# FFN weight-sum loads moved from the sync queue to the GpSimd queue, with a reordered first-FFN vector sequence and mixer scalar sequence

A Trainium2 kernel in raw Bass, reviewed for correctness before it was run.

## The reference

~~~python
import jax, jax.numpy as jnp
from jax import lax
import numpy as np
D_MODEL = 1024
BATCH = 1
SEQ = 256
DEPTH = 2
N_GROUPS = 4
FOURIER_WIDTH = 512
FOURIER_GROUP = FOURIER_WIDTH // N_GROUPS
CONV_WIDTH = 512
CONV_K = 3
POOL_WIDTH = 512
POOL_GROUP = POOL_WIDTH // N_GROUPS
POOL_WINDOWS = (2, 4, 8, 16)
OUT_GROUP = D_MODEL // N_GROUPS
N_BRANCHES = 3
D_FF = 2816
EPS = 1e-6
OFF_F = 0
OFF_B = OFF_F + FOURIER_WIDTH
OFF_C = OFF_B + CONV_WIDTH
OFF_V = OFF_C + CONV_WIDTH
OFF_P = OFF_V + CONV_WIDTH
OFF_G = OFF_P + POOL_WIDTH
IN_WIDTH = OFF_G + N_BRANCHES * D_MODEL
def rmsnorm(x, g):
    xf = x.astype(jnp.float32)
    y = xf * lax.rsqrt(jnp.mean(xf * xf, axis=-1, keepdims=True) + EPS)
    return (y * g.astype(jnp.float32)).astype(x.dtype)
def swiglu(h, w1, w3, w2):
    return (jax.nn.silu(h @ w1) * (h @ w3)) @ w2
def fourier_mix(u, w_map):
    b, s, _ = u.shape
    ug = u.reshape(b, s, N_GROUPS, FOURIER_GROUP).astype(jnp.float32)
    f = jnp.fft.fftn(ug, axes=(1, 3), norm="ortho").real.astype(u.dtype)
    y = jnp.einsum("bsgc,gcd->bsgd", f, w_map)
    return y.reshape(b, s, D_MODEL)
def short_conv(bg, cg, v, w_conv, w_out):
    z = cg * v
    zp = jnp.pad(z, ((0, 0), (1, 1), (0, 0)))
    conv = w_conv[0] * zp[:, :-2] + w_conv[1] * zp[:, 1:-1] + w_conv[2] * zp[:, 2:]
    return (bg * conv) @ w_out
def pool_mix(u, w_map, scale):
    s = u.shape[1]
    t = jnp.arange(s, dtype=jnp.float32)
    outs = []
    for i, w in enumerate(POOL_WINDOWS):
        half = w // 2
        ug = u[..., i * POOL_GROUP:(i + 1) * POOL_GROUP].astype(jnp.float32)
        cs = jnp.pad(jnp.cumsum(ug, axis=1), ((0, 0), (1, 0), (0, 0)))
        padded = jnp.pad(cs, ((0, 0), (half, half), (0, 0)), mode="edge")
        win = padded[:, w:w + s] - padded[:, :s]
        count = jnp.minimum(t + half, float(s)) - jnp.maximum(t - half, 0.0)
        pooled = win / count[None, :, None] - ug
        outs.append(pooled.astype(u.dtype) @ w_map[i])
    return jnp.concatenate(outs, axis=-1) * scale
def first_inputs(seed: int = 0) -> dict:
    key = jax.random.key(seed)
    ks = jax.random.split(key, 20)
    f32 = jnp.float32
    def nrm(k, shape, fan_in):
        return jax.random.normal(k, shape, f32) * (fan_in ** -0.5)
    def gain(k, shape):
        return 1.0 + 0.02 * jax.random.normal(k, shape, f32)
    L, D = DEPTH, D_MODEL
    return {
        "x": jax.random.normal(ks[0], (BATCH, SEQ, D), f32),
        "g_ffn1": gain(ks[1], (L, D)),
        "w1_a": nrm(ks[2], (L, D, D_FF), D),
        "w3_a": nrm(ks[3], (L, D, D_FF), D),
        "w2_a": nrm(ks[4], (L, D_FF, D), D_FF),
        "g_mix": gain(ks[5], (L, D)),
        "w_in": nrm(ks[6], (L, D, IN_WIDTH), D),
        "w_fourier": nrm(ks[7], (L, N_GROUPS, FOURIER_GROUP, OUT_GROUP), FOURIER_GROUP),
        "w_conv": nrm(ks[8], (L, CONV_K, CONV_WIDTH), CONV_K),
        "w_conv_out": nrm(ks[9], (L, CONV_WIDTH, D), CONV_WIDTH),
        "w_pool": nrm(ks[10], (L, N_GROUPS, POOL_GROUP, OUT_GROUP), POOL_GROUP),
        "pool_scale": gain(ks[11], (L, D)),
        "w_o": nrm(ks[12], (L, D, D), D),
        "g_ffn2": gain(ks[13], (L, D)),
        "w1_b": nrm(ks[14], (L, D, D_FF), D),
        "w3_b": nrm(ks[15], (L, D, D_FF), D),
        "w2_b": nrm(ks[16], (L, D_FF, D), D_FF),
        "g_final": gain(ks[17], (D,)),
    }
def first_block(x, g_ffn1, w1_a, w3_a, w2_a, g_mix, w_in, w_fourier, w_conv, w_conv_out,
              w_pool, pool_scale, w_o, g_ffn2, w1_b, w3_b, w2_b, g_final):
    b, s, d = x.shape
    for l in range(DEPTH):
        h = rmsnorm(x, g_ffn1[l])
        x = x + 0.5 * swiglu(h, w1_a[l], w3_a[l], w2_a[l])
        h = rmsnorm(x, g_mix[l])
        p = h @ w_in[l]
        gates = jax.nn.sigmoid(p[..., OFF_G:].astype(jnp.float32)).astype(x.dtype)
        gates = gates.reshape(b, s, N_BRANCHES, d)
        y_f = fourier_mix(p[..., OFF_F:OFF_B], w_fourier[l])
        y_c = short_conv(p[..., OFF_B:OFF_C], p[..., OFF_C:OFF_V], p[..., OFF_V:OFF_P],
                         w_conv[l], w_conv_out[l])
        y_p = pool_mix(p[..., OFF_P:OFF_G], w_pool[l], pool_scale[l])
        merged = gates[:, :, 0] * y_f + gates[:, :, 1] * y_c + gates[:, :, 2] * y_p
        x = x + merged @ w_o[l]
        h = rmsnorm(x, g_ffn2[l])
        x = x + 0.5 * swiglu(h, w1_b[l], w3_b[l], w2_b[l])
    return rmsnorm(x, g_final)
SWA_HEADS = 8
SWA_KV_HEADS = 2
SWA_HEAD_DIM = 64
SWA_WINDOW = 128
SWA_BLOCK = 128
ROPE_THETA = 10000.0
GLA_HEADS = 4
GLA_DK = D_MODEL // 2 // GLA_HEADS
GLA_DV = D_MODEL // GLA_HEADS
GLA_GATE_RANK = 16
GLA_TAU = 16.0
GLA_CHUNK = 64
SWA_Q_W = SWA_HEADS * SWA_HEAD_DIM
SWA_KV_W = SWA_KV_HEADS * SWA_HEAD_DIM
GLA_K_W = GLA_HEADS * GLA_DK
GLA_V_W = GLA_HEADS * GLA_DV
IN_SPLITS = (SWA_Q_W, SWA_KV_W, SWA_KV_W, GLA_K_W, GLA_K_W, GLA_V_W, GLA_V_W, GLA_GATE_RANK, D_MODEL, D_MODEL)
IN_COLS = sum(IN_SPLITS)
def rmsnorm_2(x, g):
    xf = x.astype(jnp.float32)
    y = xf * lax.rsqrt(jnp.mean(xf * xf, axis=-1, keepdims=True) + EPS)
    return (y * g.astype(jnp.float32)).astype(x.dtype)
def swiglu_2(h, w_gate, w_up, w_down):
    return (jax.nn.silu(h @ w_gate) * (h @ w_up)) @ w_down
def split_cols(z, sizes):
    idx = np.cumsum(np.array(sizes))[:-1].tolist()
    return jnp.split(z, idx, axis=-1)
def rope_tables(T):
    inv_freq = ROPE_THETA ** (-jnp.arange(0, SWA_HEAD_DIM, 2, dtype=jnp.float32) / SWA_HEAD_DIM)
    ang = jnp.arange(T, dtype=jnp.float32)[:, None] * inv_freq[None, :]
    return jnp.cos(ang), jnp.sin(ang)
def apply_rope(x, cos, sin):
    x1, x2 = jnp.split(x, 2, axis=-1)
    c = cos[None, :, None, :]
    s = sin[None, :, None, :]
    return jnp.concatenate([x1 * c - x2 * s, x2 * c + x1 * s], axis=-1)
def swa_attention(q, k, v, q_gain, k_gain, sinks, cos, sin):
    B, T = q.shape[0], q.shape[1]
    G = SWA_HEADS // SWA_KV_HEADS
    nb = T // SWA_BLOCK
    q = apply_rope(rmsnorm_2(q, q_gain).astype(jnp.float32), cos, sin)
    k = apply_rope(rmsnorm_2(k, k_gain).astype(jnp.float32), cos, sin)
    v = v.astype(jnp.float32)
    q = q.reshape(B, nb, SWA_BLOCK, SWA_KV_HEADS, G, SWA_HEAD_DIM)
    k = k.reshape(B, nb, SWA_BLOCK, SWA_KV_HEADS, SWA_HEAD_DIM)
    v = v.reshape(B, nb, SWA_BLOCK, SWA_KV_HEADS, SWA_HEAD_DIM)
    def band(t):
        prev = jnp.pad(t[:, :-1], ((0, 0), (1, 0), (0, 0), (0, 0), (0, 0)))
        return jnp.concatenate([prev, t], axis=2)
    kb, vb = band(k), band(v)
    s = jnp.einsum('bnqhgd,bnkhd->bnhgqk', q, kb) * (SWA_HEAD_DIM ** -0.5)
    i = jnp.arange(SWA_BLOCK)[:, None]
    j = jnp.arange(2 * SWA_BLOCK)[None, :]
    rel = i + SWA_BLOCK - j
    blk = jnp.arange(nb)[:, None, None]
    valid = (rel >= 0) & (rel < SWA_WINDOW) & ((blk > 0) | (j >= SWA_BLOCK))
    s = jnp.where(valid[None, :, None, None], s, -jnp.inf)
    sink = sinks.astype(jnp.float32).reshape(1, 1, SWA_KV_HEADS, G, 1, 1)
    m = jnp.maximum(jnp.max(s, axis=-1, keepdims=True), sink)
    p = jnp.exp(s - m)
    denom = jnp.sum(p, axis=-1, keepdims=True) + jnp.exp(sink - m)
    o = jnp.einsum('bnhgqk,bnkhd->bnqhgd', p / denom, vb)
    return o.reshape(B, T, SWA_Q_W)
def gla_attention(q, k, v, log_a):
    B, T = q.shape[0], q.shape[1]
    nc = T // GLA_CHUNK
    def chunks(t, d):
        return t.astype(jnp.float32).reshape(B, nc, GLA_CHUNK, GLA_HEADS, d).transpose(1, 0, 3, 2, 4)
    qc = chunks(q, GLA_DK) * (GLA_DK ** -0.5)
    kc = chunks(k, GLA_DK)
    vc = chunks(v, GLA_DV)
    gc = chunks(log_a, GLA_DK)
    causal = jnp.tril(jnp.ones((GLA_CHUNK, GLA_CHUNK), dtype=bool))[:, :, None]
    def step(S, inp):
        qi, ki, vi, gi = inp
        b = jnp.cumsum(gi, axis=-2)
        b_last = b[:, :, -1:, :]
        o_inter = jnp.einsum('bhtc,bhcv->bhtv', qi * jnp.exp(b), S)
        diff = b[:, :, :, None, :] - b[:, :, None, :, :]
        decay = jnp.exp(jnp.where(causal, diff, -jnp.inf))
        attn = jnp.einsum('bhtsc,bhsc->bhts', qi[:, :, :, None, :] * decay, ki)
        o_intra = jnp.einsum('bhts,bhsv->bhtv', attn, vi)
        S = jnp.exp(b_last[:, :, 0, :])[..., None] * S + jnp.einsum('bhsc,bhsv->bhcv', ki * jnp.exp(b_last - b), vi)
        return S, o_inter + o_intra
    S0 = jnp.zeros((B, GLA_HEADS, GLA_DK, GLA_DV), jnp.float32)
    _, o = lax.scan(step, S0, (qc, kc, vc, gc))
    return o.transpose(1, 0, 3, 2, 4).reshape(B, T, GLA_HEADS, GLA_DV)
def second_inputs(seed: int = 0) -> dict:
    key = jax.random.key(seed)
    ks = jax.random.split(key, 24)
    L, D = DEPTH, D_MODEL
    def w(k, shape, fan_in):
        return jax.random.normal(k, shape, jnp.float32) * (fan_in ** -0.5)
    def gain(k, shape):
        return 1.0 + 0.02 * jax.random.normal(k, shape, jnp.float32)
    return {
        "x": jax.random.normal(ks[0], (BATCH, SEQ, D), jnp.float32),
        "ffn1_norm": gain(ks[1], (L, D)),
        "ffn1_w_gate": w(ks[2], (L, D, D_FF), D),
        "ffn1_w_up": w(ks[3], (L, D, D_FF), D),
        "ffn1_w_down": w(ks[4], (L, D_FF, D), D_FF),
        "mix_norm": gain(ks[5], (L, D)),
        "w_in": w(ks[6], (L, D, IN_COLS), D),
        "swa_q_norm": gain(ks[7], (L, SWA_HEAD_DIM)),
        "swa_k_norm": gain(ks[8], (L, SWA_HEAD_DIM)),
        "swa_sinks": 0.5 * jax.random.normal(ks[9], (L, SWA_HEADS), jnp.float32),
        "gla_w_gate": w(ks[10], (L, GLA_GATE_RANK, GLA_K_W), GLA_GATE_RANK),
        "gla_gate_bias": 0.1 * jax.random.normal(ks[11], (L, GLA_K_W), jnp.float32),
        "gla_out_norm": gain(ks[12], (L, GLA_V_W)),
        "w_proj_a": w(ks[13], (L, SWA_Q_W, D), SWA_Q_W),
        "w_proj_b": w(ks[14], (L, GLA_V_W, D), GLA_V_W),
        "w_out": w(ks[15], (L, D, D), D),
        "ffn2_norm": gain(ks[16], (L, D)),
        "ffn2_w_gate": w(ks[17], (L, D, D_FF), D),
        "ffn2_w_up": w(ks[18], (L, D, D_FF), D),
        "ffn2_w_down": w(ks[19], (L, D_FF, D), D_FF),
    }
def second_block(x, ffn1_norm, ffn1_w_gate, ffn1_w_up, ffn1_w_down, mix_norm, w_in,
              swa_q_norm, swa_k_norm, swa_sinks, gla_w_gate, gla_gate_bias, gla_out_norm,
              w_proj_a, w_proj_b, w_out, ffn2_norm, ffn2_w_gate, ffn2_w_up, ffn2_w_down):
    B, T = x.shape[0], x.shape[1]
    cos, sin = rope_tables(T)
    for l in range(DEPTH):
        h = rmsnorm_2(x, ffn1_norm[l])
        x = x + 0.5 * swiglu_2(h, ffn1_w_gate[l], ffn1_w_up[l], ffn1_w_down[l])
        h = rmsnorm_2(x, mix_norm[l])
        z = h @ w_in[l]
        q_a, k_a, v_a, q_b, k_b, v_b, r_b, g_lr, gate_a, gate_b = split_cols(z, IN_SPLITS)
        o_a = swa_attention(q_a.reshape(B, T, SWA_HEADS, SWA_HEAD_DIM),
                            k_a.reshape(B, T, SWA_KV_HEADS, SWA_HEAD_DIM),
                            v_a.reshape(B, T, SWA_KV_HEADS, SWA_HEAD_DIM),
                            swa_q_norm[l], swa_k_norm[l], swa_sinks[l], cos, sin).astype(x.dtype)
        log_a = jax.nn.log_sigmoid((g_lr @ gla_w_gate[l] + gla_gate_bias[l]).astype(jnp.float32)) / GLA_TAU
        o_b = gla_attention(q_b.reshape(B, T, GLA_HEADS, GLA_DK),
                            k_b.reshape(B, T, GLA_HEADS, GLA_DK),
                            v_b.reshape(B, T, GLA_HEADS, GLA_DV),
                            log_a.reshape(B, T, GLA_HEADS, GLA_DK))
        o_b = rmsnorm_2(o_b, gla_out_norm[l].reshape(GLA_HEADS, GLA_DV)).reshape(B, T, GLA_V_W).astype(x.dtype)
        o_b = o_b * jax.nn.silu(r_b)
        y_a = o_a @ w_proj_a[l]
        y_b = o_b @ w_proj_b[l]
        merged = jax.nn.sigmoid(gate_a) * y_a + jax.nn.sigmoid(gate_b) * y_b
        x = x + merged @ w_out[l]
        h = rmsnorm_2(x, ffn2_norm[l])
        x = x + 0.5 * swiglu_2(h, ffn2_w_gate[l], ffn2_w_up[l], ffn2_w_down[l])
    return x
def setup_inputs(seed=0):
    out = dict(first_inputs(seed))
    for name, value in second_inputs(seed + 1).items():
        if name != "x":
            out[name + "_2"] = value
    return out
def reference(
    x, g_ffn1, w1_a, w3_a, w2_a, g_mix, w_in, w_fourier, w_conv, w_conv_out, w_pool, pool_scale,
    w_o, g_ffn2, w1_b, w3_b, w2_b, g_final, ffn1_norm_2, ffn1_w_gate_2, ffn1_w_up_2,
    ffn1_w_down_2, mix_norm_2, w_in_2, swa_q_norm_2, swa_k_norm_2, swa_sinks_2, gla_w_gate_2,
    gla_gate_bias_2, gla_out_norm_2, w_proj_a_2, w_proj_b_2, w_out_2, ffn2_norm_2,
    ffn2_w_gate_2, ffn2_w_up_2, ffn2_w_down_2,
):
    x = first_block(
        x, g_ffn1, w1_a, w3_a, w2_a, g_mix, w_in, w_fourier, w_conv, w_conv_out, w_pool,
        pool_scale, w_o, g_ffn2, w1_b, w3_b, w2_b, g_final,
    )
    return second_block(
        x, ffn1_norm_2, ffn1_w_gate_2, ffn1_w_up_2, ffn1_w_down_2, mix_norm_2, w_in_2,
        swa_q_norm_2, swa_k_norm_2, swa_sinks_2, gla_w_gate_2, gla_gate_bias_2, gla_out_norm_2,
        w_proj_a_2, w_proj_b_2, w_out_2, ffn2_norm_2, ffn2_w_gate_2, ffn2_w_up_2, ffn2_w_down_2,
    )
_drawn_inputs = setup_inputs
def setup_inputs(seed=0):
    import zlib
    import numpy as np
    out = dict(_drawn_inputs(seed))
    spreads = {}
    factors = {'g_ffn1': 2.735,
     'pool_scale': 3.76,
     'g_ffn2': 4.143,
     'ffn1_norm_2': 3.945,
     'mix_norm_2': 2.931,
     'swa_q_norm_2': 8.0,
     'swa_k_norm_2': 8.0,
     'swa_sinks_2': 171.984,
     'gla_gate_bias_2': 2.802,
     'gla_out_norm_2': 6.006,
     'ffn2_norm_2': 4.879}
    for name, (base, spread) in spreads.items():
        noise = np.random.default_rng([zlib.crc32(name.encode()), seed]).standard_normal(out[name].shape)
        drawn = base * np.exp(spread * noise) if base else spread * noise
        out[name] = __import__('jax').numpy.asarray(drawn.astype(out[name].dtype))
    for name, factor in factors.items():
        out[name] = (out[name] * factor).astype(out[name].dtype)
    return out
~~~

## The kernel before

This version passed the check below.

Parts that the change does not touch are left out, as marked.

~~~python
import concourse.bass as bass
from concourse import mybir
from contextlib import ExitStack
import numpy as np
F32 = mybir.dt.float32
F32R = mybir.dt.float32r
I32 = mybir.dt.int32
ACT = mybir.ActivationFunctionType
ALU = mybir.AluOpType
AX_X = mybir.AxisListType.X
P = 128
T = 256
MT = T // P
D = 1024
DC = D // P
FF = 2816
FG = FF // 256
FC = FF // P
EPS = 1e-6
WARM = 11
PAIR = (0, 2, 1)
SPACER = 32
RAW = 3
HL = 4
SUPER, PAIRS = 2, 4
QUARTER = 512 * PAIRS
QUARTERS = ("21", "22", "11", "12")
MIXED = range(1, 1 + SUPER * PAIRS)
ALONE = ((0, 1, 18, 19), (20, 21))
def each(kind, name):
    return tuple((kind, name, s) for s in range(SUPER))
DOWN = ((("plain", 0, 0),) + each("sum", "U") + each("quarter", "11") + (("quarter", "21", 0), ("plain", 0, 1))
        + each("sum", "T2") + (("quarter", "21", 1), ("quarter", "22", 0)) + each("sum", "T3") + (("sum", "T4", 0), ("quarter", "22", 1), ("sum", "T4", 1), ("plain", 1, 0), ("plain", 1, 1)))
AT = {part: i for i, part in enumerate(DOWN)}
EARLY = ("plain", 0, 1)
HALF_LAST = AT["sum", "T4", SUPER - 1]
LAYERS = 2
FFN_UNITS = 2 * FG + len(DOWN)
SETS = ({name: 9 + i for i, name in enumerate(("11", "U", "T2", "21", "T3", "22", "T4"))},
        {"11": 25, "U": 26, "T2": 27, "21": 28, "T3": 29, "22": 30, "T4": 32})
SET_SUMS = [units[name] for units in SETS for name in ("U", "T2", "T3", "T4")]
SUMMED = {"U": 0, "T3": 1, "T2": 2, "22": 3}
MIX_UNITS = {1: 38, 2: 36}
LAYER_UNITS = {b: 2 * FFN_UNITS + MIX_UNITS[b] for b in (1, 2)}
SPECTRUM = P // 2 + 1
SHORT = {1: {FFN_UNITS + u: 512 for u in (8, 18, 31, 33)},
# ... lines 47 to 51 left out
UNITS_BEFORE = {1: 0, 2: LAYERS * LAYER_UNITS[1]}
TOTAL_UNITS = LAYERS * (LAYER_UNITS[1] + LAYER_UNITS[2])
FFN_RING = (True,) * (2 * FG) + tuple(part[0] != "sum" and part != EARLY for part in DOWN)
MIX_RING = {1: tuple(u not in SET_SUMS for u in range(MIX_UNITS[1])), 2: (True,) * MIX_UNITS[2]}
RING = [ring for b in (1, 2) for _ in range(LAYERS) for ring in FFN_RING + MIX_RING[b] + FFN_RING]
FOURTH = 3
RING[FOURTH] = False
RING_UNITS = [u for u, ring in enumerate(RING) if ring]
RING_PLACE = {u: n for n, u in enumerate(RING_UNITS)}
OFF_F, OFF_B, OFF_C, OFF_V, OFF_P, OFF_G = range(0, 6 * 512, 512)
VEC_ROWS = {1: (("g_ffn1", DC), ("g_mix", DC), ("g_ffn2", DC), ("w_conv", 12)),
            2: (("ffn1_norm_2", DC), ("mix_norm_2", DC), ("ffn2_norm_2", DC), ("gla_out_norm_2", DC))}
PER = {b: sum(n for _, n in VEC_ROWS[b]) for b in (1, 2)}
V_BASE = {1: 0, 2: LAYERS * PER[1]}
V_FINAL = V_BASE[2] + LAYERS * PER[2]
V_FOLDED = V_FINAL + DC
V_GAIN = {"ffn0": 0, "mix": DC, "ffn1": 2 * DC}
V_CONV = V_OUT_NORM = 3 * DC
FIRST_PARTS = tuple(slice(2 * i, 2 * i + 2) for i in range(4))
HEADS, KV_HEADS, HEAD_DIM = 8, 2, 64
QK_HEADS = HEADS + 2 * KV_HEADS
QK = QK_HEADS * HEAD_DIM
GLA_HEADS, DK, DV, RANK = 4, 128, 256, 16
TAU = 16.0
IN2 = {"qa": 0, "kv": 512, "qb": 768, "kb": 1280, "vb": 1792, "rb": 2816, "glr": 3840, "ga": 3856, "gb": 4880}
LEVELS = 8
KV_GLR = 256 + RANK
N_MIX2 = 4
GATE_ROWS = 80
CUM = 260
POOL_REACH = 8
# ... lines 83 to 127 left out
SMALL_OPS = (
# ... lines 129 to 135 left out
FOUR_BANKS = SMALL_OPS.index(("turned", 1))
BANK = {op: (6, 7, 4, 5)[i % 4] if i < FOUR_BANKS else (6, 7)[i % 2] for i, op in enumerate(SMALL_OPS)}
READ_BY_SCALAR = ("glt", "kb", "qb", "qkt", "prob_t", "cum")
# ... lines 139 to 141 left out
def build(nc, a, known):
    ctx = ExitStack()
    counts = Counts()
    def semaphore(name):
        return ctx.enter_context(nc.semaphore(name))
    def signal(name):
        out = semaphore(name)
        counts.names[id(out)] = name
        return out
    with ctx:
        def sb(stack, name, shape, dt=F32):
            return stack.enter_context(nc.sbuf_tensor(name, shape, dt))
# ... lines 154 to 174 left out
        psum = ctx.enter_context(nc.psum_tensor("psum", [P, 8, 512], F32))
# ... lines 176 to 291 left out
        raw_in = [semaphore(f"raw_in{r}") for r in range(RAW)]
        hi_done = semaphore("hi_done")
        w_ready = semaphore("w_ready")
        w_used = semaphore("w_used")
        low_done = semaphore("low_done")
        scaled_done = semaphore("scaled_done")
        pair_free = semaphore("pair_free")
        gate_done = semaphore("gate_done")
        hid_done = semaphore("hid_done")
        ht_hi_done = semaphore("ht_hi_done")
        ht_done = semaphore("ht_done")
        x_whole = semaphore("x_whole")
        x_half = semaphore("x_half")
        x_in = semaphore("x_in")
        ident_in = semaphore("ident_in")
        vecs_in = semaphore("vecs_in")
        norm_in = semaphore("norm_in")
        xt_part_in = [semaphore(f"xt_part_in{i}") for i in range(4)]
        warm = semaphore("warm")
        first_m = semaphore("first_m")
        out_ready = semaphore("out_ready")
        folded = semaphore("folded")
        xgf_done = semaphore("xgf_done")
        tables1_in = semaphore("tables1_in")
        tables2_in = semaphore("tables2_in")
        first_in = [[semaphore(f"first_in{u}_{i}") for i in range(3)] for u in range(2)]
        third_in = semaphore("third_in")
        fourth_in = semaphore("fourth_in")
        first_hi = semaphore("first_hi")
        first_ready = semaphore("first_ready")
        mix_in = semaphore("mix_in")
        gfin_in = semaphore("gfin_in")
        stored = semaphore("stored")
        left_in = [semaphore(f"left_in{s}") for s in range(SUPER)]
        right_in = [semaphore(f"right_in{s}") for s in range(SUPER)]
        left_added = [semaphore(f"left_added{s}") for s in range(SUPER)]
        right_added = [semaphore(f"right_added{s}") for s in range(SUPER)]
        sums_done = semaphore("sums_done")
        sums_hi = semaphore("sums_hi")
        taken = semaphore("taken")
        early_in = semaphore("early_in")
        set_left_in = semaphore("set_left_in")
        set_left_added = semaphore("set_left_added")
        set_right_in = semaphore("set_right_in")
        set_right_added = semaphore("set_right_added")
        set_summed = semaphore("set_summed")
# ... lines 338 to 344 left out
        def loaded(e, u):
            return 32 * (e.place(u) // RAW + 1) - 16
        def ffns(e, f):
            return 2 * e.layer() + f
        def ffn_blocks(e, f, b):
            return FC * (2 * e.layer() + f) + b + 1
        def ffn_pairs(e, f, i):
            return FG * (2 * e.layer() + f) + i + 1
        def flat(ht, i):
# ... lines 354 to 384 left out
        def bank_of(n, name):
            return 2 + 2 * n if name == "21" else 1 if name in ("U", "22") else 0
        def quarter(e, w2, q, s):
            return a[w2 + "_quarters"][rows_of((e.lay * SUPER * 4 + s * 4 + QUARTERS.index(q)) * P, P), :]
        def plain_rows(e, w2, half, i):
            first = sum(len(chunks) for chunks in ALONE[:i])
            return a[w2 + "_alone"][rows_of((2 * e.lay + half) * P, P), 512 * first:512 * (first + len(ALONE[i]))]
        block = ctx.enter_context(nc.Block())
        @block.sync
        def _(eng):
# ... lines 395 to 397 left out
            def load(u, halves):
                r = e.place(u) % RAW
                eng.wait_ge(w_ready, RAW + RING_UNITS[e.place(u) - RAW] + 1)
                for dst, src in halves:
                    eng.dma_start(dst(raw[:, r, :]), src).then_inc(raw_in[r], 16)
            def chunked(first, k, cols):
                return lambda slot: slot[:, first:first + k * cols].rearrange("p (k n) -> p k n", k=k)
            def gate_up(w, b, u):
                load(u, [(chunked(1024 * j, 1, 1024), w[rows_of(b * P, P), 1024 * j:1024 * j + 1024].unsqueeze(1))
                         for j in range(2)])
            def first_piece(u, i):
                cols = slice(512 * i, 512 * i + 512)
                eng.dma_start(raw[:, u, cols], a["t_gate_up_1a"][rows_of(u * P, P), cols]
                              ).then_inc(first_in[u][i] if i < 3 else raw_in[u], 16)
            def plain(w, per_layer, row, col, u, chunks=4, cols=512):
                k = chunks // 2
                row += e.lay * per_layer
                load(u, [(chunked(j * k * cols, k, cols),
                          w[row + j * k * P:row + (j + 1) * k * P, col:col + cols].rearrange("(k p) n -> p k n", p=P))
                         for j in range(2)])
            def wide(w, u, col, cols=512):
                for k in range(2):
                    plain(w, D, 4 * P * k, col, u + k, 4, cols)
            def sum_load(out, q, s, w2, semaphore):
                half = QUARTER // 2
                for j in range(2):
                    cols = slice(j * half, j * half + half)
                    eng.dma_start(out[:, s, cols], quarter(e, w2, q, s)[:, cols]).then_inc(semaphore[s], 16)
            def down_load(u, part, w2):
                if part[0] == "plain":
                    _, half, i = part
                    n, rows = 512 * len(ALONE[i]), plain_rows(e, w2, half, i)
                else:
                    n, rows = QUARTER, quarter(e, w2, part[1], part[2])
                load(u, [(chunked(j * n // 2, 1, n // 2), rows[:, j * n // 2:(j + 1) * n // 2].unsqueeze(1))
                         for j in range(2)])
            def ffn_loads(u0, f, gate_up_w, w2):
                for b in range(2 * FG):
                    if e.unit(u0 + b) > FOURTH:
                        gate_up(gate_up_w, e.lay * FC + b, u0 + b)
                    if b in (8, 10, 13, 16):
                        s = 0 if b in (8, 13) else 1
                        eng.wait_ge(ht_done, ffn_pairs(e, f, 1))
                        if b in (8, 10):
                            sum_load(left_sums, "11", s, w2, left_in)
                        else:
                            sum_load(right_sums, "12", s, w2, right_in)
                for i, part in enumerate(DOWN):
                    if i == AT["sum", "T2", 0] and (e.block, e.lay) == (1, LAYERS - 1) and u0 > 0:
                        eng.wait_ge(ht_done, ffn_pairs(e, f, FG - 1))
                        eng.dma_start(gfin[:, :], a["g_final"].rearrange("(a n) -> a n", a=1).partition_broadcast(P)
                                      ).then_inc(gfin_in, 16)
                    if part == EARLY:
                        eng.wait_ge(w_used, units(e, u0 + 2 * FG - 1, HL))
                        rows = plain_rows(e, w2, part[1], part[2])
                        for j in range(2):
                            cols = slice(512 * j, 512 * j + 512)
                            eng.dma_start(early_tile[:, cols], rows[:, cols]).then_inc(early_in, 16)
                    elif part[0] != "sum":
                        down_load(u0 + 2 * FG + i, part, w2)
            def set_load(u, q, n):
                load(u, [(chunked(1024 * j, 1, 1024), set_quarter(e, q, n)[:, 1024 * j:1024 * j + 1024].unsqueeze(1))
                         for j in range(2)])
            def mix1_loads(u0):
                w_in = flat(a["w_in"])
                def fourier(u, n):
                    load(u, [(chunked(512 * j, 1, 512),
                              a["t_fourier"][rows_of((2 * e.lay + n) * P, P), 512 * j:512 * j + 512].unsqueeze(1))
# ... lines 466 to 550 left out
            for _ in e.layers(1):
                ffn_loads(0, 0, a["t_gate_up_1a"], "w2_a")
                eng.wait_ge(w_ready, units(e, 2 * FG + AT["sum", "T3", SUPER - 1], RAW))
                eng.dma_start(cs[:, :, :], a["t_cs"].rearrange("(m p) n -> p m n", p=P)).then_inc(tables1_in, 16)
                eng.dma_start(cc[:, :, :], a["t_cc"].rearrange("p (a n) -> p a n", a=3)).then_inc(tables1_in, 16)
# ... lines 556 to 559 left out
            for _ in e.layers(2):
                ffn_loads(0, 0, a["t_gate_up_2a"], "ffn1_w_down_2")
                eng.wait_ge(w_ready, units(e, 2 * FG + AT["sum", "T3", SUPER - 1], RAW))
                for out, src in ((triangle[:, :], a["t_triangle"]),
                                 (pairs[:, :, :], a["t_pairs"].rearrange("p (a n) -> p a n", a=LEVELS)),
# ... lines 565 to 580 left out
        def _(eng):
            e = Engine(eng, counts, known)
            XT, HT = (xt_hi, xt_lo), (ht_hi, ht_lo)
            def pair(p, m):
                return psum[:, 2 * p + m, :]
            def blocks(u, block, p, split, chunks, start, stop, used, cols=512, beside=False, ready=True):
# ... lines 587 to 590 left out
                if block == 0 and ready:
                    eng.wait_ge(w_ready, units(e, u, RAW))
                for i, c in enumerate(chunks):
                    w = slice((block + i) * cols, (block + i + 1) * cols)
# ... lines 595 to 605 left out
            def last_blocks(u, p, split, chunks):
                hi, lo = split
                slot = e.unit(u) % HL
                eng.wait_ge(w_ready, units(e, u, RAW))
                for m in range(MT):
                    t = slice(m * P, (m + 1) * P)
# ... lines 612 to 669 left out
            def ffn_tensor(u0, f, next_stage):
                stage = f"ffn{f}"
                def begin():
                    for i in range(4):
                        eng.wait_ge(done, e.start(done, ("xt", "ffn0", i // 2, i % 2)))
                        for u in range(2):
# ... lines 676 to 680 left out
                            else:
                                eng.wait_ge(hi_done, units(e, u))
                                hidden_high(u, PAIR[u], chunks)
                                eng.wait_ge(w_ready, units(e, u, RAW))
                            hidden_low(u, PAIR[u], chunks)
                    eng.wait_ge(first_hi, 7)
# ... lines 687 to 690 left out
                    hidden_high(2, PAIR[2], range(4, 8))
                    eng.wait_ge(w_ready, units(e, 2, RAW))
                    hidden_low(2, PAIR[2], range(4, 8))
                def first_two():
                    eng.wait_ge(w_ready, units(e, u0, RAW))
                    if stage == "ffn0":
                        eng.wait_ge(x_half, wholes(e))
                    else:
                        eng.wait_ge(done, e.after(done, ("xt", stage, 0, 1)))
                    hidden_chunks(u0, PAIR[0], (0, 1))
                    eng.wait_ge(w_ready, units(e, u0 + 1, RAW))
                    hidden_chunks(u0 + 1, PAIR[1], (0, 1))
                    if stage == "ffn0":
# ... lines 704 to 720 left out
                for b in range(3 if e.unit(u0) == 0 else 2, FC):
# ... lines 722 to 724 left out
                    if e.unit(u0) == 0:
                        eng.wait_ge(hi_done, units(e, u0 + b))
                        hidden_high(u0 + b, p, range(0, 8))
                        eng.wait_ge(w_ready, units(e, u0 + b, RAW))
                        hidden_low(u0 + b, p, range(0, 8))
                        if b == FOURTH:
                            rstd_spread()
                        continue
                    eng.wait_ge(w_ready, units(e, u0 + b, RAW))
                    if b == 2:
                        ahead = 6 if stage == "ffn0" and (e.block, e.lay) == (2, 0) else 2
# ... lines 736 to 745 left out
                LEFT = {"11": lambda i: token_half(2 * i + 1, 0), "21": lambda i: token_half(2 * i, 0),
# ... lines 747 to 749 left out
                EACH, BOTH = pair(0, 0), pair(0, 1)
                OUT = {"11": (EACH, True, True), "T2": (EACH, False, True), "T3": (EACH, False, True),
                       "U": (BOTH, True, True), "21": (pair(2, 0), False, True), "T4": (pair(2, 1), False, True),
                       "22": (pair(1, 0), True, False)}
                def products(name, groups=range(SUPER)):
                    out, start, stop = OUT[name]
                    resumed = name in ("T2", "T3")
                    for s in groups:
                        u = u0 + 2 * FG + AT["quarter" if name in QUARTERS else "sum", name, s]
                        slot = e.unit(u) % HL
                        eng.wait_ge(w_ready, units(e, u, RAW))
                        for k in range(PAIRS):
                            hi, lo = LEFT[name](MIXED.start + s * PAIRS + k)
# ... lines 763 to 773 left out
                eng.wait_ge(pair_free, ffn_blocks(e, f, FC - 3))
                eng.wait_ge(ht_done, ffn_pairs(e, f, 9))
                alone(0, 0, True, False)
                eng.wait_ge(pair_free, ffn_blocks(e, f, FC - 1))
                products("U")
                products("11")
                products("21", (0,))
                eng.wait_ge(ht_done, ffn_pairs(e, f, 10))
                alone(0, 1, False, False)
                eng.wait_ge(taken, 2 * ffns(e, f) + 1)
                products("T2")
                products("21", (1,))
                products("22", (0,))
                eng.wait_ge(taken, 2 * ffns(e, f) + 2)
                products("T3")
                products("T4", (0,))
# ... lines 790 to 801 left out
            def mix1_tensor(u0):
                MERGED = (mt1_hi, mt1_lo)
# ... lines 804 to 856 left out
                def product(n, name):
                    out = psum[:, bank_of(n, name), :]
                    u = u0 + set_unit(n, name)
                    slot = e.unit(u) % HL
                    eng.wait_ge(w_ready, units(e, u, RAW))
                    for i in range(DC // 2):
                        hi, lo = left(name, i)
# ... lines 864 to 945 left out
            def mix2_tensor(u0):
                MERGED, OA, OB = (mt2_hi, mt2_lo), (oa_hi, oa_lo), (ob_hi, ob_lo)
# ... lines 948 to 1175 left out
        def _(eng):
# ... lines 1177 to 1185 left out
            def sum_split(u, f, name, s):
                if name == "T3":
                    eng.wait_ge(right_added[s], 16 * (ffns(e, f) + 1))
                else:
                    eng.wait_ge(left_added[s], 16 * (3 * ffns(e, f) + ("U", "T2", "T4").index(name) + 1))
                eng.wait_ge(w_used, units(e, u))
                nc.scalar.activation(whi[:, e.unit(u) % HL, 0:QUARTER], sum_tile(name, s), ACT.Copy).then_inc(hi_done, 1)
            def fourth_split():
                eng.wait_ge(fourth_in, 32)
                nc.scalar.activation(whi[:, FOURTH, :], right_sums[:, 0, :], ACT.Copy).then_inc(hi_done, 1)
            def early_split(u, f):
                eng.wait_ge(early_in, 32 * (ffns(e, f) + 1))
                eng.wait_ge(w_used, units(e, u))
                nc.scalar.activation(whi[:, e.unit(u) % HL, 0:1024], early_tile[:, :], ACT.Copy).then_inc(hi_done, 1)
# ... lines 1200 to 1253 left out
            def ffn_scalar(u0, f, next_stage):
# ... lines 1255 to 1261 left out
                def gates(i):
                    eng.wait_ge(scaled_done, ffn_pairs(e, f, i))
                    nc.scalar.activation(gate_up[:, :, 0, :], gate_up[:, :, 0, :], ACT.Silu).then_inc(gate_done, 1)
                def hidden_hi(i):
                    eng.wait_ge(hid_done, ffn_pairs(e, f, i))
                    n = 3 * P if i in MIXED else 4 * P
                    nc.scalar.activation(flat(ht_hi, i)[:, 0:n], hid.rearrange("p two t -> p (two t)")[:, 0:n],
                                         ACT.Copy).then_inc(ht_hi_done, 1)
                def sums_rounded(i):
                    n = i - MIXED.start
                    eng.wait_ge(sums_done, len(MIXED) * ffns(e, f) + n + 1)
                    nc.scalar.activation(sa_hi[:, n, :, :], psum[:, 7, 0:3 * P].rearrange("p (k t) -> p k t", k=3), ACT.Copy)
                    nc.scalar.activation(flat(ht_hi, i)[:, 3 * P:4 * P], psum[:, 7, 3 * P:4 * P], ACT.Copy).then_inc(
# ... lines 1275 to 1345 left out
            def mix1_scalar(u0):
# ... lines 1347 to 1374 left out
                                         scale=cc[:, 2, 0:1]).then_inc(acted, e.mark(acted, ("fq", j)))
                eng.wait_ge(done, e.after(done, ("wf", 0)))
                split(u0 + 8)
                for j in range(2):
                    turned_hi(pl_hi, ("pl", j), 6 + j, 2 * j)
                to_sbuf(("tok", "B"), tok, 2, u0 + 5)
                split(u0 + 9)
                set_sum_split(0, "U")
                def sigmoid(out, src, m):
                    return nc.scalar.activation(out, src, ACT.Sigmoid, scale=rstd[:, m:m + 1])
                def gate(n, branch, p, u):
                    multiplied(u)
                    for m in range(MT):
                        last = sigmoid(sig1[:, m, :], psum[:, 2 * p + m, :], m)
                    last.then_inc(acted, e.mark(acted, ("sig", n, branch)))
                def snapshot(label, n, name, out):
                    multiplied(u0 + set_unit(n, name))
                    nc.scalar.activation(out, psum[:, bank_of(n, name), :], ACT.Copy).then_inc(
                        acted, e.mark(acted, (label, n)))
                nc.scalar.activation(rt[:, :], rt[:, :], ACT.Sigmoid)
                set_sum_split(0, "T2")
                gate(0, "f", 1, u0 + 7)
                split(u0 + 12)
                snapshot("e1", 0, "11", z[:, 0, :])
                set_sum_split(0, "T3")
                snapshot("u", 0, "U", sigs[:, 1, 1, :])
                split(u0 + 14)
                snapshot("e2", 0, "T2", sigs[:, 1, 0, :])
                set_sum_split(0, "T4")
                split(u0 + 16)
                snapshot("e3", 0, "T3", sigs[:, 0, 1, :])
                split(u0 + 17)
                eng.wait_ge(done, e.after(done, ("wp", 0)))
                split(u0 + 18)
                for j in range(2):
                    eng.wait_ge(small, e.after(small, ("zt", j)))
                    nc.scalar.activation(zt[:, 2 * j:2 * j + 2, 1:T + 1],
                                               psum[:, 6 + j, :].rearrange("p (c t) -> p c t", c=2), ACT.Copy).then_inc(
                                                   acted, e.mark(acted, ("zt", j)))
                split(u0 + 19)
                split(u0 + 20)
                eng.wait_ge(done, e.after(done, ("merged", 0, "f")))
                gate(0, "p", 1, u0 + 17)
                split(u0 + 21)
# ... lines 1419 to 1642 left out
                if i == 0:
                    eng.wait_ge(w_used, 2)
                for u in range(2):
                    cols = slice(512 * i, 512 * i + 512)
                    eng.wait_ge(first_in[u][i] if i < 3 else raw_in[u], 16)
                    nc.scalar.activation(whi[:, u, cols], raw[:, u, cols], ACT.Copy).then_inc(
                        first_hi if i < 3 else hi_done, 1)
            for _ in e.layers(1):
                ffn_scalar(0, 0, "mix")
                mix1_scalar(FFN_UNITS)
                ffn_scalar(FFN_UNITS + MIX_UNITS[1], 1, "ffn0")
            for _ in e.layers(2):
                ffn_scalar(0, 0, "mix")
                mix2_scalar(FFN_UNITS)
                ffn_scalar(FFN_UNITS + MIX_UNITS[2], 1, "ffn0" if e.lay + 1 < LAYERS else "end")
        @block.gpsimd
        def _(eng):
            e = Engine(eng, counts, known)
            def accumulate(out, q, s, w2, semaphore):
                eng.dma_start(out[:, s, :], quarter(e, w2, q, s), accum_op=ALU.add).then_inc(semaphore[s], 16)
            def down_sums(u0, f, w2):
                for s in range(SUPER):
                    eng.wait_ge(left_in[s], 32 * (ffns(e, f) + 1))
                    accumulate(left_sums, "12", s, w2, left_added)
                for s in range(SUPER):
                    eng.wait_ge(right_in[s], 32 * (ffns(e, f) + 1))
                    accumulate(right_sums, "22", s, w2, right_added)
                for n, (before, q) in enumerate((("U", "22"), ("T2", "21"))):
                    for s in range(SUPER):
                        eng.wait_ge(left_added[s], 16 * (3 * ffns(e, f) + n + 1))
                        eng.wait_ge(w_ready, units(e, u0 + 2 * FG + AT["sum", before, s], RAW))
                        accumulate(left_sums, q, s, w2, left_added)
            def set_sums(u0):
                def load(out, q, n, semaphore):
                    eng.dma_start(out[:, :], set_quarter(e, q, n)).then_inc(semaphore, 16)
                    eng.wait_ge(semaphore, 16 * (set_turn(e, n) + 1))
                def add(out, q, n, semaphore):
                    eng.dma_start(out[:, :], set_quarter(e, q, n), accum_op=ALU.add).then_inc(semaphore, 16)
                def split_done(n, name):
                    eng.wait_ge(w_ready, units(e, u0 + set_unit(n, name), RAW))
                eng.wait_ge(done, e.after(done, ("s",)))
                load(set_left, "11", 0, set_left_in)
                add(set_left, "12", 0, set_left_added)
                eng.wait_ge(small, e.after(small, ("pl", 1)))
                load(set_right, "12", 0, set_right_in)
                add(set_right, "22", 0, set_right_added)
                split_done(0, "T3")
# ... lines 1690 to 1693 left out
                load(set_left, "11", 1, set_left_in)
                eng.wait_ge(w_ready, units(e, u0 + 19, RAW))
                add(set_left, "12", 1, set_left_added)
                split_done(1, "T2")
# ... lines 1698 to 1707 left out
        def _(eng):
            e = Engine(eng, counts, known, dve_own)
            def split(u):
                if e.unit(u) >= TOTAL_UNITS:
                    return
                eng.wait_ge(hi_done, units(e, u))
                r = e.place(u) % RAW
                n = SHORT.get(e.block, {}).get(u, 2048)
                nc.vector.tensor_tensor(wlo[:, e.unit(u) % HL, 0:n], raw[:, r, 0:n], whi[:, e.unit(u) % HL, 0:n],
                                        ALU.subtract).then_inc(w_ready, 1)
            def early_split(u):
                eng.wait_ge(hi_done, units(e, u))
                slot = e.unit(u) % HL
                nc.vector.tensor_tensor(wlo[:, slot, 0:1024], early_tile[:, :], whi[:, slot, 0:1024],
                                        ALU.subtract).then_inc(w_ready, 1)
            def sum_split(u, name, s):
                eng.wait_ge(hi_done, units(e, u))
                slot = e.unit(u) % HL
                nc.vector.tensor_tensor(wlo[:, slot, 0:QUARTER], sum_tile(name, s), whi[:, slot, 0:QUARTER],
                                        ALU.subtract).then_inc(w_ready, 1)
            def set_sum_split(n, name):
                u = FFN_UNITS + set_unit(n, name)
                eng.wait_ge(hi_done, units(e, u))
                slot = e.unit(u) % HL
                nc.vector.tensor_tensor(wlo[:, slot, :], set_tile(name)[:, :], whi[:, slot, :],
                                        ALU.subtract).then_inc(w_ready, 1)
            def set_sum(n, name):
                before, q = {"T2": ("U", "22"), "T4": ("T2", "21")}[name]
                u = FFN_UNITS + set_unit(n, q)
                eng.wait_ge(raw_in[e.place(u) % RAW], loaded(e, u))
                eng.wait_ge(w_ready, units(e, FFN_UNITS + set_unit(n, before), RAW))
                nc.vector.tensor_tensor(set_left[:, :], set_left[:, :], raw[:, e.place(u) % RAW, :],
                                        ALU.add).then_inc(set_summed, 1)
# ... lines 1741 to 1864 left out
            def ffn_vector(u0, f, next_stage):
                stage = f"ffn{f}"
                def block_summed(b):
                    eng.wait_ge(low_done, ffn_blocks(e, f, b))
                    first = 2 * PAIR[b % 3]
                    nc.vector.tensor_tensor(gate_up[:, b % 2, :, :], psum[:, first:first + 2, 0:T], low[:, :, :],
                                            ALU.add).then_inc(pair_free, 1)
                def gate_scaled(i):
                    eng.wait_ge(pair_free, ffn_blocks(e, f, 2 * i + 1))
                    part = gate_up[:, :, 0, :]
                    nc.vector.tensor_tensor(part, part, rstd_row[:, :].unsqueeze(1).to_broadcast([P, 2, T]),
                                            ALU.mult).then_inc(scaled_done, 1)
                def hidden(i):
                    eng.wait_ge(gate_done, ffn_pairs(e, f, i))
                    nc.vector.tensor_tensor(hid[:, :, :], gate_up[:, :, 1, :], gate_up[:, :, 0, :], ALU.mult).then_inc(
                        hid_done, 1)
                def hidden_lo(i):
                    eng.wait_ge(ht_hi_done, ffn_pairs(e, f, i))
                    n = 3 * P if i in MIXED else 4 * P
                    nc.vector.tensor_tensor(flat(ht_lo, i)[:, 0:n], hid.rearrange("p two t -> p (two t)")[:, 0:n],
                                            flat(ht_hi, i)[:, 0:n], ALU.subtract).then_inc(ht_done, 1)
                sa = psum[:, 7, :].rearrange("p (k t) -> p k t", k=4)
                def sums(i):
                    eng.wait_ge(hid_done, ffn_pairs(e, f, i))
                    quarters = hid.rearrange("p two (m t) -> p (two m) t", m=MT)
                    e.link(nc.vector.tensor_tensor(sa[:, 0:2, :], quarters[:, 3:1:-1, :], quarters[:, 1::2, :],
# ... lines 1891 to 1893 left out
                def sums_lo(i):
                    n = i - MIXED.start
                    eng.wait_ge(sums_hi, len(MIXED) * ffns(e, f) + n + 1)
                    nc.vector.tensor_tensor(sa_lo[:, n, :, :], sa[:, 0:3, :], sa_hi[:, n, :, :], ALU.subtract)
                    nc.vector.tensor_tensor(flat(ht_lo, i)[:, 3 * P:4 * P], sa[:, 3, :], flat(ht_hi, i)[:, 3 * P:4 * P],
# ... lines 1899 to 1906 left out
                def split_before(i):
                    eng.wait_ge(w_ready, units(e, u0 + 2 * FG + i, RAW))
                def part_to_x(m, half, bank, scale):
                    part = x[:, m, 512 * half:512 * half + 512]
                    return nc.vector.scalar_tensor_tensor(out=part, in0=bank, scalar=scale[:, m:m + 1], in1=part,
                                                          op0=ALU.mult, op1=ALU.add)
                if e.unit(u0) == 0:
                    for j in range(2):
# ... lines 1915 to 1919 left out
                        nc.vector.tensor_tensor(wlo[:, 2, cols], raw[:, 2, cols], whi[:, 2, cols],
                                                ALU.subtract).then_inc(w_ready if j else first_ready, 1)
                    block_summed(0)
                    eng.wait_ge(hi_done, FOURTH + 1)
                    nc.vector.tensor_tensor(wlo[:, FOURTH, :], right_sums[:, 0, :], whi[:, FOURTH, :],
                                            ALU.subtract).then_inc(w_ready, 1)
                    block_summed(1)
                    norm(stage, rstd)
                    eng.wait_ge(ident_in, 16)
                    rstd_diag(stage)
                    rstd_halves()
                else:
                    stage_start(stage, u0, 1)
                if e.unit(u0) > 0:
                    block_summed(0)
                    split(u0 + 4)
                    block_summed(1)
                else:
                    split(u0 + 4)
                eng.wait_ge(acted, e.after(acted, ("rstd", stage)))
                gate_scaled(0)
                if e.unit(u0) == 0:
                    eng.wait_ge(vecs_in, 16)
                    fold = vecs[:, V_FOLDED:V_FOLDED + DC]
                    nc.vector.tensor_tensor(fold, vecs[:, V_FINAL:V_FINAL + DC], vecs[:, V_BASE[2]:V_BASE[2] + DC],
                                            ALU.mult).then_inc(folded, 1)
                hidden(0)
                hidden_lo(0)
                for i in range(1, FG):
                    block_summed(2 * i)
                    if 2 * i + 3 < 2 * FG:
                        split(u0 + 2 * i + 3)
                    else:
                        down_split(2 * i + 3 - 2 * FG)
                    block_summed(2 * i + 1)
                    gate_scaled(i)
                    if 2 * i + 4 < 2 * FG:
                        split(u0 + 2 * i + 4)
                    else:
                        down_split(2 * i + 4 - 2 * FG)
                    hidden(i)
                    if i in MIXED:
                        sums(i)
                    hidden_lo(i)
                    if i in MIXED:
                        sums_lo(i)
                EACH, BOTH = psum[:, 0, :], psum[:, 1, :]
                def at(kind, name, s=SUPER - 1):
                    return AT[kind, name, s]
                def used(i):
                    multiplied(u0 + 2 * FG + i)
                for s in range(SUPER):
                    down_split(at("quarter", "11", s))
                down_split(at("quarter", "21", 0))
                down_split(at("plain", 0, 1))
                used(at("quarter", "11"))
                part_to_x(0, 0, EACH, rhalf).then_inc(taken, 1)
                for s in range(SUPER):
                    down_split(at("sum", "T2", s))
                for m in range(MT):
                    part_to_x(m, 1, BOTH, rhalf)
                down_split(at("quarter", "21", 1))
                down_split(at("quarter", "22", 0))
                used(at("sum", "T2"))
                split_before(at("quarter", "22", 0))
                part_to_x(0, 1, EACH, minus_half).then_inc(taken, 1)
                for s in range(SUPER):
                    down_split(at("sum", "T3", s))
                used(at("quarter", "21"))
                part_to_x(0, 0, psum[:, 4, :], rhalf)
                down_split(at("sum", "T4", 0))
                down_split(at("quarter", "22", 1))
                down_split(at("sum", "T4", 1))
                used(at("sum", "T3"))
# ... lines 1994 to 2564 left out
def kernel(**inputs):
# ... lines 2566 to 2570 left out
    def program(known):
        nc = bacc.Bacc("TRN2", target_bir_lowering=False, num_devices=1, dynamic_dma_scratch_size=1024)
        a = {k: nc.dram_tensor(k + "_dram", w.shape, F32, kind="ExternalInput").ap() for k, w in arrays.items()}
        a["out"] = nc.dram_tensor("out_dram", (1, T, D), F32, kind="ExternalOutput").ap()
# ... lines 2575 to 2581 left out
~~~

## The change

The base loads of the FFN down-projection weight sums now come from the GpSimd queue, next to the accumulating DMAs that extend them, so the sync queue no longer carries them. Each load becomes one full-width DMA, released by vector progress through the gate/up units. In the very first FFN, vector drains the third block's PSUM pair before it computes the low part of the first hidden pair. In the first mixer, scalar rounds the "21" quarter before it evaluates the Fourier gate, so that weight is ready sooner.

~~~diff
--- before.py
+++ after.py
@@ -417,13 +417,8 @@
                          for j in range(2)])
             def wide(w, u, col, cols=512):
                 for k in range(2):
                     plain(w, D, 4 * P * k, col, u + k, 4, cols)
-            def sum_load(out, q, s, w2, semaphore):
-                half = QUARTER // 2
-                for j in range(2):
-                    cols = slice(j * half, j * half + half)
-                    eng.dma_start(out[:, s, cols], quarter(e, w2, q, s)[:, cols]).then_inc(semaphore[s], 16)
             def down_load(u, part, w2):
                 if part[0] == "plain":
                     _, half, i = part
                     n, rows = 512 * len(ALONE[i]), plain_rows(e, w2, half, i)
@@ -434,15 +429,8 @@
             def ffn_loads(u0, f, gate_up_w, w2):
                 for b in range(2 * FG):
                     if e.unit(u0 + b) > FOURTH:
                         gate_up(gate_up_w, e.lay * FC + b, u0 + b)
-                    if b in (8, 10, 13, 16):
-                        s = 0 if b in (8, 13) else 1
-                        eng.wait_ge(ht_done, ffn_pairs(e, f, 1))
-                        if b in (8, 10):
-                            sum_load(left_sums, "11", s, w2, left_in)
-                        else:
-                            sum_load(right_sums, "12", s, w2, right_in)
                 for i, part in enumerate(DOWN):
                     if i == AT["sum", "T2", 0] and (e.block, e.lay) == (1, LAYERS - 1) and u0 > 0:
                         eng.wait_ge(ht_done, ffn_pairs(e, f, FG - 1))
                         eng.dma_start(gfin[:, :], a["g_final"].rearrange("(a n) -> a n", a=1).partition_broadcast(P)
@@ -1392,10 +1380,10 @@
                     nc.scalar.activation(out, psum[:, bank_of(n, name), :], ACT.Copy).then_inc(
                         acted, e.mark(acted, (label, n)))
                 nc.scalar.activation(rt[:, :], rt[:, :], ACT.Sigmoid)
                 set_sum_split(0, "T2")
+                split(u0 + 12)
                 gate(0, "f", 1, u0 + 7)
-                split(u0 + 12)
                 snapshot("e1", 0, "11", z[:, 0, :])
                 set_sum_split(0, "T3")
                 snapshot("u", 0, "U", sigs[:, 1, 1, :])
                 split(u0 + 14)
@@ -1660,13 +1648,18 @@
             e = Engine(eng, counts, known)
             def accumulate(out, q, s, w2, semaphore):
                 eng.dma_start(out[:, s, :], quarter(e, w2, q, s), accum_op=ALU.add).then_inc(semaphore[s], 16)
             def down_sums(u0, f, w2):
+                def sum_load(out, q, s, after, semaphore):
+                    eng.wait_ge(w_ready, units(e, u0 + after, RAW))
+                    eng.dma_start(out[:, s, :], quarter(e, w2, q, s)).then_inc(semaphore[s], 16)
+                    eng.wait_ge(semaphore[s], 16 * (ffns(e, f) + 1))
+                eng.wait_ge(scaled_done, ffn_pairs(e, f, 0))
                 for s in range(SUPER):
-                    eng.wait_ge(left_in[s], 32 * (ffns(e, f) + 1))
+                    sum_load(left_sums, "11", s, (5, 7)[s], left_in)
                     accumulate(left_sums, "12", s, w2, left_added)
                 for s in range(SUPER):
-                    eng.wait_ge(right_in[s], 32 * (ffns(e, f) + 1))
+                    sum_load(right_sums, "12", s, (10, 13)[s], right_in)
                     accumulate(right_sums, "22", s, w2, right_added)
                 for n, (before, q) in enumerate((("U", "22"), ("T2", "21"))):
                     for s in range(SUPER):
                         eng.wait_ge(left_added[s], 16 * (3 * ffns(e, f) + n + 1))
@@ -1943,11 +1936,14 @@
                     fold = vecs[:, V_FOLDED:V_FOLDED + DC]
                     nc.vector.tensor_tensor(fold, vecs[:, V_FINAL:V_FINAL + DC], vecs[:, V_BASE[2]:V_BASE[2] + DC],
                                             ALU.mult).then_inc(folded, 1)
                 hidden(0)
+                if e.unit(u0) == 0:
+                    block_summed(2)
                 hidden_lo(0)
                 for i in range(1, FG):
-                    block_summed(2 * i)
+                    if e.unit(u0) > 0 or i > 1:
+                        block_summed(2 * i)
                     if 2 * i + 3 < 2 * FG:
                         split(u0 + 2 * i + 3)
                     else:
                         down_split(2 * i + 3 - 2 * FG)
~~~

## The check

The check is the build for the chip, then a run in the instruction-level simulator with its race detector on. The run must end, and the outputs must be finite and agree with the reference within bounds. The ways it can end:

A. it passes
B. a data race: two accesses to the same memory (SBUF, PSUM or DRAM) that nothing orders, a PSUM bank conflict among them
C. a semaphore race: a wait that different increments can meet, or an increment or clear that is not ordered with a wait and can change what the wait sees
D. deadlock or hang: instructions wait on each other for ever, whether the build finds the cycle, the simulator stops, or the run times out
E. NaN or inf turns up in an output or on the way
F. wrong values: finite, but they differ from the reference by more than the check allows
G. a read of memory that was never written or still holds another tile's data, or an access out of bounds
H. the build refuses the kernel: no space, an operand or instruction that the hardware rules do not allow, or a check of the builder such as low-precision accumulation
I. the chip stops the program with an error

## The review, before the run

**Semaphore counts.** `left_in[s]` and `right_in[s]` used to receive two increments of 16 per FFN against waits of `32 * (ffns + 1)`. They now receive one of 16 against `16 * (ffns(e, f) + 1)`. The only visible waiter is GpSimd itself, immediately after issue, so the accumulate starts only when the base data has landed. `left_added` keeps three increments per FFN and `right_added` one.

**Reuse of `left_sums` and `right_sums`.** The last readers in the previous FFN are the T4 and T3 splits.
- Scalar reads the tile and raises `hi_done`. Vector waits on that, reads, and raises `w_ready`.
- The new load waits for `w_ready` at u0+5, 7, 10 or 13, all later in vector order.
- The old guard was `ht_done` pair 1. The wait on u0+5 is slightly earlier, but it follows `block_summed(2)` and `gate_scaled(0)`.
- By then tensor and scalar have finished the mixer and the norm, so mixer tiles sharing this memory are dead too.
- In the first FFN, `right_sums[:, 0, :]` holds unit 3. Vector consumes it at `FOURTH`, well before u0+10.

**Sync after the removal.** Ring loads, `early_tile`, `gfin` and the mixer tables each keep their own wait. None needs the dropped `ht_done` wait.

**Deadlock in `down_sums`.** The latest load needs the split of u0+13. The first consumer is U, at unit u0+23, and splits run about four units ahead. No cycle appears. GpSimd already issues a plain load followed by an accumulate in `set_sums`, so the DMA form is not new.

**Scalar swap.** `split(u0 + 12)` needs its `whi` slot, so unit u0+8 must be multiplied. `gate(0, "f", 1, u0 + 7)` needs only unit 7.
- A hang would require unit 8 to wait for the Fourier gate, that is, to write pair 1. Pair 2 was emptied by `to_sbuf(("tok", "B"), tok, 2, u0 + 5)` and is the natural target. The tensor code for this is not shown.
- Unit 12 ("21") writes bank 2, and the gate reads banks 2 and 3. Previously `w_ready` for unit 12 implied that the gate had run; now it does not.
- Tensor runs T2 (unit 11) first, into bank 0. It must wait for the `e1` snapshot of that bank, because the T2 split already preceded `e1`.
- Scalar still issues `e1` after the gate, so `acted` at `e1` covers the gate read.

**Vector move.** In the first FFN `block_summed(2)` now follows `hidden(0)` directly.
- It runs once: the loop skips it only for i = 1 at unit 0. `pair_free` keeps its order and total.
- It waits for `low_done` of block 2. Neither that copy nor `ht_hi_done` should need `ht_done` of pair 0, so there is no visible cycle.
- It overwrites `gate_up[:, 0]`, which `hidden(0)` has just read. Formerly the `ht_hi_done` wait inside `hidden_lo(0)` separated the two.
- If scalar copies block 2's low part before `hidden_hi(0)`, only vector program order remains. This is a write after a read on one in-order engine.
- The Trainium skill's VectorE page documents stale same-engine read-after-write, and the code guards those cases, such as `sums` waiting on `hid_done`. The page lists no such hazard for write-after-read.
- Scalar's in-place Silu on `gate_up` is ordered by `gate_done`.

**Numerics.** The same additions occur in the same order, with unchanged shapes and dtypes.

**Least trusted place:** `hidden(0)` followed by `block_summed(2)` on `gate_up`, if the detector demands a semaphore for write-after-read on one engine. Second is the bank 2 handover in the mixer.

A 0.70, B 0.17, C 0.02, D 0.06, E 0.01, F 0.02, G 0.01, H 0.01, I 0.00

Forecast: A

## The result

The version failed with a data race.

~~~text
RaceCondition: Single-core race (core 0)
WRITE(gate_up) without proper synchronization with prior op READ(gate_up) which is DVE instruction #38, but this WRITE is only synchronized with DVE instructions through #36.
Prior Instruction I-17138 : DVE TensorTensor wait:S[gate_done]>=1 out=[dt.float32@hid_set:[[512, 128], [1, 512]]] in=[dt.float32@gate_up_set+256:[[1024, 128], [512, 2], [1, 256]], dt.float32@gate_up_set:[[1024, 128], [512, 2], [1, 256]]] op=AluOpType.mult  update:S[hid_done]++1
Current Instruction I-17140 : DVE TensorTensor wait:S[low_done]>=3 out=[dt.float32@gate_up_set:[[1024, 128], [1, 512]]] in=[dt.float32@psum_set+1024:[[4096, 128], [512, 2], [1, 256]], dt.float32@low_set:[[512, 128], [1, 512]]] op=AluOpType.add  update:S[pair_free]++1
~~~

## The repair

A later version passed the same check. Against the failing version:

~~~diff
--- before.py
+++ after.py
@@ -1932,18 +1932,19 @@
                 eng.wait_ge(acted, e.after(acted, ("rstd", stage)))
                 gate_scaled(0)
                 if e.unit(u0) == 0:
                     eng.wait_ge(vecs_in, 16)
                     fold = vecs[:, V_FOLDED:V_FOLDED + DC]
                     nc.vector.tensor_tensor(fold, vecs[:, V_FINAL:V_FINAL + DC], vecs[:, V_BASE[2]:V_BASE[2] + DC],
                                             ALU.mult).then_inc(folded, 1)
                 hidden(0)
                 if e.unit(u0) == 0:
+                    eng.wait_ge(hid_done, ffn_pairs(e, f, 0))
                     block_summed(2)
                 hidden_lo(0)
                 for i in range(1, FG):
                     if e.unit(u0) > 0 or i > 1:
                         block_summed(2 * i)
                     if 2 * i + 3 < 2 * FG:
                         split(u0 + 2 * i + 3)
                     else:
                         down_split(2 * i + 3 - 2 * FG)
~~~

## Why

The fault is the new call placed between `hidden(0)` and `hidden_lo(0)`, taken only in the first FFN:

`if e.unit(u0) == 0:`
`block_summed(2)`

The tool's two instructions are these two calls. `ffn_pairs(e, f, 0)` in the first FFN is 1, which matches the prior instruction's `S[gate_done]>=1`. `ffn_blocks(e, f, 2)` is `FC * 0 + 2 + 1`, which is 3 and matches the current instruction's `S[low_done]>=3`. So the read is `hidden(0)` and the write is `block_summed(2)`.

The bytes overlap fully. `block_summed(2)` writes `gate_up[:, 2 % 2, :, :]`, which the tool prints as 512 elements per partition from offset 0. `hidden(0)` reads both halves of both blocks. In the first block these are offsets 256 to 511 for the up part and 0 to 255 for the gate part. Every element written is one that `hidden(0)` reads.

Before the change, a semaphore chain ordered the two. `hidden(0)` raises `hid_done`. Scalar's `hidden_hi(0)` waits on it with `eng.wait_ge(hid_done, ffn_pairs(e, f, i))` and raises `ht_hi_done`. Vector's `hidden_lo(0)` waits on that, and only then came `block_summed(2)`. Moving `block_summed(2)` ahead of `hidden_lo(0)` put it before that wait. Its own wait is on `low_done`, and the message shows that this does not carry the completion of `hidden(0)`.

The numbers fit. With one instruction each, `gate_scaled(0)`, the fold and `hidden(0)` are three DVE instructions in a row, and `hidden(0)` is #38, so `gate_scaled(0)` would be #36. Its completion comes back to vector through `scaled_done`, scalar's Silu and `gate_done`. Nothing that vector has waited on returns from the fold or from `hidden(0)`, so vector is synchronized only through #36. That assignment is a count over the printed lines; the tool names only #38 and the limit #36.

The repair adds one line before the moved call:

`eng.wait_ge(hid_done, ffn_pairs(e, f, 0))`

`hidden(0)` raises `hid_done` when it completes, so the wait is met only once its reads are over. That is a true ordering, so it cures the fault in the detector's terms and does not merely hide it. It cannot deadlock through its own position: `hidden(0)` stands earlier in the same queue and needs only `gate_done`. It also keeps the move's purpose, because vector waits for its own multiply and not for scalar's rounding and `ht_hi_done`.

The rest of the change is untouched by the repair, and the repaired version passed. So the GpSimd loads with their 16-step waits, the shorter sync queue, the scalar swap of `split(u0 + 12)` and `gate(0, "f", 1, u0 + 7)`, and the skip of `block_summed(2 * i)` at i = 1 did not have to change for the check to pass.

The evidence does not show which engine raises `low_done` or where in that engine's order block 2's low part falls. The message shows only that this order did not pass through a wait on `hid_done`. Putting `block_summed(2)` back after `hidden_lo(0)` would restore the earlier ordering; combined with the rest of this change, that is not run.

## On a chip

Harm on a chip is not shown. The Trainium skill's VectorE page ("VectorE: DVE Perf Modes") measures stale data when one Vector instruction reads what the previous one wrote, but it gives no measurement for a later write over an earlier read, which is the case here. What is certain is the checker's objection.

## The review in hindsight

The review found the cause and chose another letter. It named "`hidden(0)` followed by `block_summed(2)` on `gate_up`" as the least trusted place, saw that the `ht_hi_done` wait had separated the two, and even stated the condition under which "only vector program order remains". It then gave B 0.17 and forecast A.

The sentence "The page lists no such hazard for write-after-read." is true; the step that went wrong was to rest the forecast on it. It asks whether the silicon is known to misbehave. The check asks whether a semaphore orders the two accesses. The review leaned on the assumption that program order on one engine would satisfy the detector, though it named the doubt, and it cited the code's own-engine guards for read-after-write alone.

The printed code spoke against that assumption. In `set_sum`, vector waits with `eng.wait_ge(w_ready, units(e, FFN_UNITS + set_unit(n, before), RAW))` before it overwrites `set_left`. Vector itself raises `w_ready`, in `set_sum_split`, after reading the sum tile. Scalar's read of that tile was already covered by the `hi_done` wait there. `set_tile` is not printed, but `set_sum` builds T2 and T4 in `set_left`, so that wait appears to guard vector's own earlier read against vector's own later write, the same pattern as `hidden(0)` and `block_summed(2)`. With it in view, B deserved more than 0.17.

## What to carry to other kernels

When an instruction is moved earlier on one engine, list the waits it has jumped over and ask which orderings they carried by way of other engines. A wait meant for one buffer may have been the only proof that the same engine's previous read of another buffer was complete. Here the race detector reported a write after a read on the Vector engine because no semaphore that the engine had waited on covered the read; program order was not enough for it. In this repair a wait on the reader's own completion semaphore, at the count which that reader's completion brings, supplied the order.
